# A change to a kernel

A Trainium2 kernel in Tile. Each change is traced through the code before it is run; then its result is given, and at the end why.

## The inputs

From the reference program:

~~~python
D_MODEL = 1024
BATCH = 1
SEQ = 1024
DEPTH = 2
PLE_DIM = 256
MIX_WIDTH = D_MODEL
N_GROUPS_MIX = 4
GROUP_WIDTH = MIX_WIDTH // N_GROUPS_MIX
BLOCK = 128
MLA_HEADS = 4
MLA_Q_RANK = 256
MLA_KV_RANK = 128
MLA_NOPE = 64
MLA_ROPE = 32
MLA_V = GROUP_WIDTH // MLA_HEADS
ROPE_THETA = 10000.0
HY_WIDTH = GROUP_WIDTH
HY_ORDER = 2
HY_EMB = 33
HY_BANDS = (HY_EMB - 1) // 2
HY_FILTER_HIDDEN = 64
HY_FAST_DECAY = 0.3
HY_SLOW_DECAY = 1.5
HY_TARGET = 1e-2
SWA_HEADS = 4
SWA_KV_HEADS = 2
SWA_HEAD_DIM = GROUP_WIDTH // SWA_HEADS
SWA_WINDOW = 128
SSD_D_INNER = GROUP_WIDTH
SSD_HEAD_DIM = 64
SSD_HEADS = SSD_D_INNER // SSD_HEAD_DIM
SSD_GROUPS = 2
SSD_STATE = 128
SSD_CHUNK = BLOCK
D_FF = 2816
SHORT_CONV = 3
LN_EPS = 1e-5
RMS_EPS = 1e-6
NEG_INF = -1e30
ALPHA = (2.0 * DEPTH) ** 0.25
BETA = (8.0 * DEPTH) ** -0.25
IN_WIDTH = sum(IN_SPLITS)
IN_OFFSETS = [int(v) for v in np.cumsum(IN_SPLITS)[:-1]]
kernel_name = "hybrid_parallel_group_encoder"
~~~

The reference program's inputs, by name, type and shape:

~~~text
x: float32 [1, 1024, 1024]
p: float32 [2, 1, 1024, 256]
emb_ln_g: float32 [1024]
emb_ln_b: float32 [1024]
w_in: float32 [2, 1024, 2728]
mla_q_norm: float32 [2, 256]
mla_kv_norm: float32 [2, 128]
mla_w_uq: float32 [2, 256, 384]
mla_w_ukv: float32 [2, 128, 512]
hy_conv_w: float32 [2, 3, 768]
hy_conv_b: float32 [2, 768]
hy_f_w1: float32 [2, 33, 64]
hy_f_b1: float32 [2, 64]
hy_f_freq: float32 [2, 64]
hy_f_w2: float32 [2, 64, 64]
hy_f_b2: float32 [2, 64]
hy_f_w3: float32 [2, 64, 1024]
hy_bias: float32 [2, 2, 256]
swa_sink: float32 [2, 4]
ssd_conv_w: float32 [2, 3, 768]
ssd_conv_b: float32 [2, 768]
ssd_dt_bias: float32 [2, 2, 4]
ssd_a_log: float32 [2, 2, 4]
ssd_d: float32 [2, 2, 4]
mix_norm_g: float32 [2, 1024]
w_out: float32 [2, 1024, 1024]
ln1_g: float32 [2, 1024]
ln1_b: float32 [2, 1024]
ffn_w_gate: float32 [2, 1024, 2816]
ffn_w_up: float32 [2, 1024, 2816]
ffn_conv_w: float32 [2, 3, 2816]
ffn_conv_b: float32 [2, 2816]
ffn_w_down: float32 [2, 2816, 1024]
ln2_g: float32 [2, 1024]
ln2_b: float32 [2, 1024]
ple_w_proj: float32 [2, 256, 1024]
ple_w_gate: float32 [2, 1024, 1024]
ple_b_gate: float32 [2, 1024]
ln3_g: float32 [2, 1024]
ln3_b: float32 [2, 1024]
~~~

## The kernel

This version passes the check below. Parts that the changes do not touch are left out, as marked.

~~~python
import math
from contextlib import ExitStack, contextmanager
import numpy as np
import concourse.bass as bass
import concourse.tile as tile
from concourse import mybir
from concourse._compat import with_exitstack
F32 = mybir.dt.float32
F32R = mybir.dt.float32r
AF = mybir.ActivationFunctionType
ALU = mybir.AluOpType
AX = mybir.AxisListType
PSUM = bass.MemoryType.PSUM
DRAM = bass.MemoryType.DRAM
RIGHT = "right"
L, T, D, FF = 2, 1024, 1024, 2816
NF = FF // 128
ALPHA = (2.0 * L) ** 0.25
LN_EPS, RMS_EPS = 1e-5, 1e-6
SQ2 = math.sqrt(2.0)
GAMMA = {1: 0.0, 2: SQ2, 3: -SQ2}
CHUNKS = ((0, 2), (2, 4), (4, 7), (7, 10), (10, 13), (13, 16), (16, 19), (19, 22))
C_HYC, C_SSDC, C_FFC, C_GQ, C_GKV, C_MIX, C_D, C_MLP, C_SINK, C_DTB, C_ALOG = (
    0, 24, 48, 136, 138, 139, 147, 151, 154, 158, 166)
NPP = 174
T_CQ, T_CKV, T_HY, T_SQ, T_SK, T_SV, T_Z, T_X, T_B, T_C = 0, 2, 3, 9, 11, 12, 13, 15, 17, 19
NT_IN = 21
def r(ap):
    return ap.bitcast(F32)
def interleave(*flows):
    live = [[g, 0, n] for g, n in flows]
    while live:
        f = min(live, key=lambda f: f[1] / f[2])
        try:
            next(f[0])
            f[1] += 1
        except StopIteration:
            live.remove(f)
def stagger(items):
    items, live = iter(items), []
    while True:
        new = next(items, None)
        if new is not None:
            live.append(new)
        if not live:
            return
        for g in list(live):
            if next(g, live) is live:
                live.remove(g)
        yield
def run(flow):
    for _ in flow:
        pass
class Trunk:
    def __init__(self, ctx, tc, t):
        self.ctx, self.tc, self.nc, self.t = ctx, tc, tc.nc, t
    def pool(self, st, name, bufs=1, **kw):
        return st.enter_context(self.tc.tile_pool(name=name, bufs=bufs, **({} if "space" in kw else {"reuse_waits": "tile"}), **kw))
    @contextmanager
    def in_order(self, *engines):
        traced = self.nc.cur_bb.bb.instructions
        last = traced[-1]
        yield
        start = next(k for k in reversed(range(len(traced))) if traced[k] is last) + 1
        prev = {}
        for i in traced[start:]:
            if i.engine in engines:
                if i.engine in prev:
                    self.tc.add_manual_dep(i, prev[i.engine], mybir.DependencyInfo(
                        mybir.DependencyClass.NoSync, mybir.DependencyReason.DATA), reason="in_order")
                prev[i.engine] = i.name
    def act(self, out, in_, func=AF.Copy, **kw):
        self.nc.scalar.activation(out, in_, func, **kw)
    def tt(self, out, a, b, op, eng=None):
        (eng or self.nc.vector).tensor_tensor(out, a, b, op=op)
    def stt(self, out, a, s, b, op0, op1):
        self.nc.vector.scalar_tensor_tensor(out, a, s, b, op0=op0, op1=op1)
    def split(self, hi, lo, src, eng=None):
        self.act(hi, src)
        self.tt(lo, src, r(hi), ALU.subtract, eng)
    def mm(self, out, terms):
        n = len(terms)
        for i, (a, b) in enumerate(terms):
            ins = self.nc.tensor.matmul(out, a, b, start=i == 0, stop=i == n - 1)
        return ins.ins
    @staticmethod
    def p3(ahi, alo, bhi, blo):
        return [(ahi, bhi), (ahi, blo), (alo, bhi)]
    def one(self, dt=F32):
        return self.ps1.tile([128, 512], dt, name="ps", tag="ps")
    def two(self):
        return self.ps2.tile([128, 1024], F32, name="pp", tag="pp")
    def load_w(self, src, shape, pool=None, tag="whl", eng=None, bufs=None):
        nc = self.nc
        raw = self.wp.tile(shape, F32, name="wraw", tag="wraw", bufs=2)
        nc.sync.dma_start(raw, src)
        pool = pool or self.wp
        kw = {"bufs": 4} if pool is self.wp else {"bufs": bufs} if bufs else {}
        hi = pool.tile(shape, F32R, name="wh", tag=tag, **kw)
        lo = pool.tile(shape, F32R, name="wl", tag=tag, **kw)
        self.split(hi, lo, raw, eng or nc.gpsimd)
        return hi, lo
    def new_x(self):
        ts = [[[self.xp.tile([128, 4, 512], F32R, name="x", tag="X") for _ in range(2)] for _ in range(2)] for _ in range(2)]
        return tuple([[ts[hf][kg][i] for hf in range(2)] for kg in range(2)] for i in range(2))
    @staticmethod
    def xcol(x, k, c0, n):
        return x[k // 4][c0 // 512][:, k % 4, c0 % 512:c0 % 512 + n]
# ... lines 109 to 121 left out
    def to_x_after(self, x, H, t0, t1, ins, pair=False):
        with self.tc.issue_after(ins):
            for i in range(t0, t1):
                self.to_x(x, H[i], i, pair)
    def load_ln(self, pool, g, b):
        gt = pool.tile([128, D], F32, name="lng", tag="lng", bufs=1)
        bt = pool.tile([128, D], F32, name="lnb", tag="lnb", bufs=1)
        self.nc.sync.dma_start(gt, g.to_broadcast([128, D]))
        self.nc.sync.dma_start(bt, b.to_broadcast([128, D]))
        return gt, bt
    def layer_norm(self, h, gb, eps=None, first=None):
# ... lines 133 to 135 left out
        mv = self.sm.tile([128, 2], F32, name="mv")
        nc.vector.bn_aggr(mv, st)
        nb = self.sm.tile([128, 1], F32, name="nb")
        nc.vector.tensor_scalar(nb, mv[:, 0:1], -1.0, None, op0=ALU.mult)
        rs = self.sm.tile([128, 1], F32, name="rs")
        nc.gpsimd.tensor_tensor(rs, mv[:, 1:2], self.eps_ln if eps is None else eps, op=ALU.add)
        nc.gpsimd.tensor_tensor(rs, rs, self.mhalf, op=ALU.pow)
        nc.gpsimd.tensor_tensor(nb, nb, rs, op=ALU.mult)
        def scale():
            self.act(h, h, AF.Identity, scale=rs, bias=nb)
        def affine(fast=False, halves=False):
            if not halves:
                self.tt(h, h, gb[0], ALU.mult)
            for hf in range(2):
                cs = slice(hf * 512, (hf + 1) * 512)
                eng = nc.vector if hf and fast else nc.gpsimd
                if halves:
                    self.tt(h[:, cs], h[:, cs], gb[0][:, cs], ALU.mult, eng)
                self.tt(h[:, cs], h[:, cs], gb[1][:, cs], ALU.add, eng)
        return scale, affine
    def ln_half(self, h, i, st=None):
        if st is None:
            st = self.sm.tile([128, 2, 6], F32, name="st")
        self.nc.vector.bn_stats(st[:, i, :], h[:, i * 512:(i + 1) * 512])
        return st
    def constants(self):
        nc, t = self.nc, self.t
        cp = self.pool(self.ctx, "cst")
        self.ident = cp.tile([128, 128], F32, name="ident")
        nc.sync.dma_start(self.ident, t["c_ident"])
        self.tri = cp.tile([128, 2, 128], F32, name="tri")
        nc.sync.dma_start(self.tri, t["c_tri"])
        self.mask = cp.tile([128, 2, 128], F32R, name="mask")
        nc.gpsimd.dma_start(self.mask, t["c_mask"])
        self.identr = cp.tile([128, 128], F32R, name="identr")
        nc.gpsimd.dma_start(self.identr, t["c_ident"])
        one = cp.tile([128, 1], F32, name="ones")
        nc.vector.memset(one, 1.0)
        self.ones = one.to_broadcast([128, 128])
        self.rope = cp.tile([128, 2, 8, 2, 16], F32, name="rope")
        nc.sync.dma_start(self.rope, t["c_rope"])
        self.eps_ln = cp.tile([128, 1], F32, name="eps_ln")
        nc.vector.memset(self.eps_ln, LN_EPS)
        self.eps_ln1 = cp.tile([128, 1], F32, name="eps_ln1")
        nc.vector.memset(self.eps_ln1, LN_EPS / ALPHA ** 2)
        self.zero = cp.tile([128, 1], F32, name="zero")
        nc.vector.memset(self.zero, 0.0)
        self.mhalf = cp.tile([128, 1], F32, name="mhalf")
        nc.vector.memset(self.mhalf, -0.5)
        self.pp = []
        for l in range(L):
            p = cp.tile([128, NPP], F32, name=f"pp{l}")
            nc.sync.dma_start(p, t["pp"][l])
            self.pp.append(p)
    def build(self):
# ... lines 191 to 198 left out
        self.khat = [[self.dram.tile([128, 3 if q == 0 else 2, 512], F32, name=f"khat{l}_{q}")
# ... lines 200 to 213 left out
    def embed(self, mu):
        self.hres = self.dram.tile([T, D], F32, name="hres0")
        x = self.new_x()
        with ExitStack() as st:
            hp = self.pool(st, "hp0", 8)
            hs = []
            for tt in range(8):
                hs.append(hp.tile([128, D], F32, name="h", tag="h"))
# ... lines 222 to 234 left out
    def sin_of(self, fp, out, pre):
        nc = self.nc
        k = fp.tile([64, T], F32, name="k")
        nc.vector.tensor_scalar(k, pre, 1.0 / (2 * math.pi), 12582912.0, op0=ALU.mult, op1=ALU.add)
        nc.vector.tensor_scalar(k, k, 12582912.0, None, op0=ALU.subtract)
        c1 = 6.28125
        c2 = float(np.float32(np.round((2 * math.pi - c1) * 2 ** 21) / 2 ** 21))
        c3 = 2 * math.pi - c1 - c2
        for c in (c1, c2, c3):
            self.stt(pre, k, -c, pre, ALU.mult, ALU.add)
        nc.vector.tensor_scalar(pre, pre, 3.1415925, -3.1415925, op0=ALU.min, op1=ALU.max)
        self.act(out, pre, AF.Sin)
    def filters(self, l):
        nc, t, pp = self.nc, self.t, self.pp[l]
        with ExitStack() as st:
            f1 = self.pool(st, f"f1_{l}")
            s = f1.tile([128, T], F32R, name="s")
            sr = f1.tile([128, T], F32R, name="sr")
            w3h = f1.tile([128, T], F32R, name="w3h")
            w3l = f1.tile([128, T], F32R, name="w3l")
            with ExitStack() as s0:
                f0 = self.pool(s0, f"f0_{l}")
                feat = f0.tile([33, T], F32, name="feat")
                nc.sync.dma_start(feat, t["c_feat"])
                w1 = f0.tile([33, 64], F32, name="w1")
                nc.sync.dma_start(w1, t["hy_f_w1"][l])
                w2 = f0.tile([64, 64], F32, name="w2")
                nc.sync.dma_start(w2, t["hy_f_w2"][l])
                w3 = f0.tile([128, T], F32, name="w3")
# ... lines 264 to 267 left out
                for i, w in enumerate((w1, w2)):
                    pre = f0.tile([64, T], F32, name="pre")
# ... lines 270 to 274 left out
                    hn = f0.tile([64, T], F32, name=f"hn{i}")
# ... lines 276 to 288 left out
            for n in range(2):
                cn = slice(n * 256, (n + 1) * 256)
                bias = f2.tile([1, 256], F32, name="bias")
                nc.sync.dma_start(bias, t["hy_bias"][l, :, cn])
                km = fk.tile([128, 8, 256], F32, name="km")
                kp = fk.tile([128, 8, 256], F32, name="kp")
                for tt in range(8):
                    cs = slice(tt * 128, (tt + 1) * 128)
                    dec = f2.tile([128, 2, 256], F32, name="dec")
                    nc.sync.dma_start(dec, t["c_decay"][tt])
                    hk = f2.tile([128, 2, 256], F32, name="hk")
# ... lines 300 to 310 left out
                for q, hi, lo in self.bruun(f2, fl(km), fl(kp), 256):
                    fm = self.load_f(f2, "c_fwd", q)
                    kt = f2.tile([128, 2, 256], F32, name="kt")
# ... lines 314 to 319 left out
                    if q == 0:
                        k2 = f2.tile([128, 256], F32, name="k2", bufs=1)
# ... lines 322 to 327 left out
    def load_f(self, pool, name, q):
        m = pool.tile([128, 2, 2, 256], F32R, name=name, tag=name)
        self.nc.gpsimd.dma_start(m, self.t[name][q])
        return m[:, 0], m[:, 1]
    def bruun(self, pool, zm, zp, C):
        nc = self.nc
        def B(a, i, n):
            return a[:, i * C:(i + n) * C]
        for kind in range(4):
            w = pool.tile([128, 4 * C], F32, name="l1", tag="l1")
            if kind < 2:
                self.tt(w, B(zm, 0, 4), B(zm, 4, 4), ALU.subtract if kind else ALU.add, nc.gpsimd if kind else nc.vector)
            else:
                sg = SQ2 if kind == 2 else -SQ2
                if kind == 2:
                    t0 = pool.tile([128, 2 * C], F32, name="t0", tag="l1a", bufs=1)
                    t1 = pool.tile([128, 2 * C], F32, name="t1", tag="l1b", bufs=1)
# ... lines 345 to 348 left out
            if kind:
                bt = math.sqrt(2.0 - GAMMA[kind])
                u0 = pool.tile([128, 2 * C], F32, name="u0", tag="l2t", bufs=1)
                self.tt(B(u0, 0, 1), B(w, 0, 1), B(w, 2, 1), ALU.subtract)
                self.stt(B(u0, 1, 1), B(w, 3, 1), 1.0 - GAMMA[kind], B(w, 1, 1), ALU.mult, ALU.add)
            for s in range(2):
                v = pool.tile([128, 2 * C], F32, name="v", tag="l2")
# ... lines 356 to 361 left out
                hi = pool.tile([128, 2 * C], F32R, name="rh", tag="rh")
                lo = pool.tile([128, 2 * C], F32R, name="rl", tag="rl")
                self.split(hi, lo, v, nc.vector if s else nc.gpsimd)
                yield 2 * kind + s, hi, lo
    def conv_fft(self, l, n, pool, z, feature_major, out):
        nc = self.nc
        cn = slice(n * 256, (n + 1) * 256)
        def B(a, i, k):
            return a[:, :, i * 128:(i + k) * 128] if feature_major else a[:, i * 256:(i + k) * 256]
        def new(nb, name, **kw):
            if feature_major:
                return pool.tile([128, 2, nb * 128], F32, name=name, **kw)
            return pool.tile([128, nb * 256], F32, name=name, **kw)
        def spectrum(q, hi, lo):
            fm = self.load_f(pool, "c_fwd", q)
            kt = pool.tile([128, 2, 256], F32, name="kt")
# ... lines 378 to 384 left out
            a = pool.tile([128, 2, 256], F32, name="pa")
            b = pool.tile([128, 2, 256], F32, name="pb", bufs=1)
            if q == 0:
                k2 = pool.tile([128, 256], F32, name="k2", bufs=1)
# ... lines 389 to 391 left out
            else:
                self.tt(a, zv, kt[:, 0:1, :].to_broadcast([128, 2, 256]), ALU.mult)
            self.tt(b, zv, kt[:, 1:2, :].to_broadcast([128, 2, 256]), ALU.mult)
            self.tt(a[:, 0, :], a[:, 0, :], b[:, 1, :], ALU.subtract)
            self.tt(a[:, 1, :], a[:, 1, :], b[:, 0, :], ALU.add)
            ph = pool.tile([128, 2, 256], F32R, name="ph")
            pl = pool.tile([128, 2, 256], F32R, name="pl")
# ... lines 399 to 402 left out
        def inverse(q, ph, pl):
# ... lines 404 to 423 left out
            else:
# ... lines 425 to 428 left out
                self.tt(d, first, ov, ALU.subtract)
                self.stt(B(w, 0, 1), B(d, 1, 1), -1.0 / bt, B(s, 0, 1), ALU.mult, ALU.add)
                self.stt(B(w, 1, 1), B(d, 0, 1), -(1.0 - GAMMA[kind]) / bt, B(s, 1, 1), ALU.mult, ALU.add)
                self.act(B(w, 2, 1), B(d, 1, 1), scale=-1.0 / bt)
                self.act(B(w, 3, 1), B(d, 0, 1), scale=1.0 / bt)
            polys.append(w)
            if kind == 1:
                p, qq = polys
# ... lines 437 to 441 left out
            elif kind == 3:
                p, qq = polys[2:]
                ym = st["ym"]
                for i, (src, c) in enumerate(((2, -1 / SQ2), (0, -1 / SQ2), (2, -1 / SQ2), (0, 1 / SQ2))):
                    if i == 0:
                        self.tt(B(p, 2, 2), B(p, 2, 2), B(qq, 2, 2), ALU.subtract)
                        self.tt(B(ym, 0, 2), B(ym, 0, 2), B(qq, 0, 2), ALU.add, nc.gpsimd)
                        self.tt(B(ym, 2, 2), B(ym, 2, 2), B(qq, 2, 2), ALU.add, nc.gpsimd)
                        self.tt(B(p, 0, 2), B(p, 0, 2), B(qq, 0, 2), ALU.subtract)
                    self.stt(B(ym, 2 * i, 2), B(p, src, 2), c, B(ym, 2 * i, 2), ALU.mult, ALU.add)
        ahead = None
        for q, hi, lo in self.bruun(pool, z, z, 256):
# ... lines 454 to 460 left out
    def in_start(self, l, tile_i):
        if tile_i is None:
            raw = self.wp.tile([128, 8, 64], F32, name="wraw", tag="wraw", bufs=2)
            self.nc.sync.dma_start(raw, self.t["w_krdt"][l])
            w = self.wp.tile([128, 8, 2, 64], F32R, name="wh", tag="whl", bufs=4)
            self.split(w[:, :, 0], w[:, :, 1], raw, self.nc.gpsimd)
        else:
            w = self.load_w(self.t["w_in"][l, tile_i], [128, 8, 128])
        return w, self.two()
    def in_half(self, x, w, ps, hf):
        c0 = hf * 512
        if not isinstance(w, tuple):
            return self.hl_products(ps[:, c0:c0 + 512], [(w[:, k], self.xcol(x[0], k, c0, 512), self.xcol(x[1], k, c0, 512))
                                                         for k in range(8)])
        return self.mm(ps[:, c0:c0 + 512], [t for k in range(8) for t in self.p3(
            w[0][:, k, :], w[1][:, k, :], self.xcol(x[0], k, c0, 512), self.xcol(x[1], k, c0, 512))])
    def in_proj(self, l, x, tile_i):
        w, ps = self.in_start(l, tile_i)
        for hf in range(2):
            self.in_half(x, w, ps, hf)
            if hf == 0:
                yield
        return ps
    def conv3(self, out, ps, cw):
        self.act(out, ps, AF.Identity, scale=cw[:, 1:2], bias=cw[:, 3:4])
        self.stt(out[:, 1:T], ps[:, 0:T - 1], cw[:, 0:1], out[:, 1:T], ALU.mult, ALU.add)
        self.stt(out[:, 0:T - 1], ps[:, 1:T], cw[:, 2:3], out[:, 0:T - 1], ALU.mult, ALU.add)
    def mixers(self, l, x, mu, late, st0):
        nc, t, pp, tc = self.nc, self.t, self.pp[l], self.tc
        dr = lambda n, s: self.dram.tile(s, F32, name=f"{n}{l}")
        yd = [dr(f"y{g}", [128, 2, T]) for g in range(4)]
        x2d, zd = dr("x2", [128, 2, T]), dr("z", [128, 2, T])
        qd, kd, vd, cd = dr("sq", [128, 2, T]), dr("sk", [128, T]), dr("sv", [128, T]), dr("cq", [128, 3, T])
        xbc = [dr(n, [128, 2, T]) for n in ("xs", "bs", "cs")]
        res, sw = {}, ExitStack()
        ss = self.sm.tile([128, 4, 8], F32, name="ss")
        def scalars(su, ps):
            kd40 = self.wp.tile([40, T], F32, name="wraw", tag="wraw", bufs=2)
            self.act(kd40, ps[64:104])
            self.tt(kd40, kd40, ps[0:40], ALU.add)
            pt = self.one()
            ptv = pt[:, 0:320].rearrange("p (a b) -> p a b", b=40)
            for k in range(8):
                nc.tensor.transpose(ptv[:, k, :], kd40[:, k * 128:(k + 1) * 128], self.ident[0:40, 0:40])
            kr = mu.tile([128, 8, 32], F32, name="kr")
            krt = su.tile([128, 8, 32], F32, name="krt")
            v4 = lambda a: a.rearrange("p a (b c) -> p a b c", b=2)
            self.tt(v4(kr), v4(ptv[:, :, 0:32]), self.rope[:, 0], ALU.mult)
            self.tt(v4(krt), v4(ptv[:, :, 0:32])[:, :, ::-1, :], self.rope[:, 1], ALU.mult)
            self.tt(kr, kr, krt, ALU.add)
            res["kr"] = kr
            res["scal"] = self.ssd_scalars(l, su, ptv[:, :, 32:40])
        def plain(pr, ti, dst=None, func=AF.Copy):
            ps = yield from self.in_proj(l, x, ti)
            cv = pr.tile([128, T], F32, name="cv")
            self.act(cv, ps, func)
            if dst is not None:
                nc.sync.dma_start(dst, cv)
            return cv
        def rank_norm(pr, cvs, k0):
            n = len(cvs)
            for hf in range(2):
                cs = slice(hf * 512, (hf + 1) * 512)
                sq = pr.tile([128, 512], F32, name="csq", bufs=1)
                self.act(sq, cvs[0][:, cs], AF.Square)
                if n == 2:
                    s1 = self.one()
                    self.act(s1, cvs[1][:, cs], AF.Square)
                    self.tt(sq, sq, s1, ALU.add)
                rs = self.inv_rms(sq, 128 * n)
                for j, cv in enumerate(cvs):
                    k = C_GQ + k0 + j
                    self.stt(cv[:, cs], cv[:, cs], pp[:, k:k + 1], rs, ALU.mult, ALU.mult)
            for j, cv in enumerate(cvs):
                nc.sync.dma_start(cd[:, k0 + j], cv)
        def proj(pr, su, head, v, x1):
            scalars(su, head[0][1])
            yield
            def conv(ti, c0, ps=None, silu=False):
                if ps is None:
                    ps = yield from self.in_proj(l, x, ti)
                cv = pr.tile([128, T], F32, name="cv")
                self.conv3(cv, ps, pp[:, c0:c0 + 4])
                if silu:
                    self.act(cv, cv, AF.Silu)
                return cv
            def ssd_in(i, ps=None):
                cv = yield from conv(T_X + i, C_SSDC + 4 * i, ps, True)
                nc.sync.dma_start(xbc[i // 2][:, i % 2], cv)
            def turn(cv, i):
                dst = (v, x1)[i // 2]
                for hf in range(2):
                    pt = self.one()
                    for j in range(4):
                        c0 = (hf * 4 + j) * 128
                        nc.tensor.transpose(pt[:, j * 128:(j + 1) * 128], cv[:, c0:c0 + 128], self.ident)
                    self.act(dst[:, hf * 4:hf * 4 + 4, (i % 2) * 128:(i % 2) * 128 + 128],
                             pt.rearrange("p (j c) -> p j c", j=4))
            yield from ssd_in(0, head[1][1])
            yield
            for i in range(6):
                cv = yield from conv(T_HY + i, C_HYC + 4 * i)
                if i >= 4:
                    nc.sync.dma_start(x2d[:, i - 4, :], cv)
                else:
                    turn(cv, i)
                yield
            for i in range(1, 6):
                yield from ssd_in(i)
                yield
            yield from plain(pr, T_SV, vd)
            yield
            yield from plain(pr, T_SK, kd)
            yield
            for i in range(2):
                yield from plain(pr, T_SQ + i, qd[:, i])
                yield
            ckv = yield from plain(pr, T_CKV)
            yield
            rank_norm(pr, [ckv], 2)
            cq = [(yield from plain(pr, T_CQ))]
            yield
            cq.append((yield from plain(pr, T_CQ + 1)))
            yield
            rank_norm(pr, cq, 0)
            for i in range(2):
                yield from plain(pr, T_Z + i, zd[:, i], AF.Silu)
                yield
        def hyena(st, v, x1):
            yield from self.filters(l)
            hy = self.pool(st, f"hy{l}", 2)
            flat = lambda a: a.rearrange("p a c -> p (a c)")
            o = {}
            yield from self.conv_fft(l, 0, hy, flat(v), False, o)
            for i in range(4):
                cs = slice(i * 512, (i + 1) * 512)
                self.tt(flat(v)[:, cs], o["y"][:, cs], flat(x1)[:, cs], ALU.mult, nc.gpsimd if i % 2 else nc.vector)
            x2 = hu.tile([128, 2, T], F32, name="x2", tag="x1")
            nc.sync.dma_start(x2, x2d)
            for _ in range(3):
                yield
            yield from self.conv_fft(l, 1, hy, flat(v), True, o)
            for hf in range(2):
                cs = slice(hf * 512, (hf + 1) * 512)
                self.tt(x2[:, :, cs], x2[:, :, cs], o["y"][:, :, cs], ALU.mult, nc.gpsimd if hf else nc.vector)
                nc.sync.dma_start(yd[1][:, :, cs], x2[:, :, cs])
                yield
        su = None
        with ExitStack() as ssu:
            with ExitStack() as st:
# ... lines 611 to 617 left out
                hu = self.pool(st, f"hu{l}")
                pr = self.pool(st, f"pr{l}", 2)
                v = hu.tile([128, 8, 256], F32, name="v")
                x1 = hu.tile([128, 8, 256], F32, name="x1")
                interleave((hyena(st, v, x1), 27 + 8 + 3 + 8 + 2), (proj(pr, su, head, v, x1), 42))
            m1 = self.pool(st0, f"m1_{l}")
            w2 = self.pool(sw, f"w2_{l}", 2, side=RIGHT)
            att = {}
            with ExitStack() as st:
                mc = self.pool(st, f"mc{l}", 2)
                interleave((self.ssd(l, st, res["scal"], xbc, zd, yd[3]), 44), (self.swa(l, w2, yd[2], qd, kd, vd), 32),
                           (self.mla_keys(l, mc, m1, att, cd, res["kr"]), 50))
            sw.close()
        rows, ahead = {}, {}
        def out_ahead():
            for _ in range(28):
                yield
            rows[1] = self.out_weights(l, 1, self.wp)
            for hf in range(2):
                ahead[hf] = y = self.wp.tile([128, 2, 512], F32, name="wraw", tag="wraw", bufs=2)
                nc.sync.dma_start(y, yd[1][:, :, hf * 512:(hf + 1) * 512])
                yield
                sq = m2.tile([128, 2, 512], F32, name="sq", bufs=1)
                sums = self.squares(ss, 1, hf, [y[:, j] for j in range(2)], [sq[:, j] for j in range(2)])
                yield
                sums()
        with ExitStack() as sa:
            m2 = self.pool(sa, f"m2_{l}", 2)
            interleave((self.mla(l, m2, att, yd[0]), 40), (out_ahead(), 36))
        return yd, ss, rows, ahead
    def token_sums(self, sq):
        ps = self.one()[:, 0:4]
        for j in range(4):
            self.nc.tensor.matmul(ps[:, j:j + 1], sq[:, j * 128:(j + 1) * 128], self.ones[:, 0:1], start=True, stop=True)
        return ps
    def inv_rms(self, sq, n):
        nc = self.nc
        m = self.sm.tile([128, 4], F32, name="ms")
        nc.vector.tensor_scalar(m, self.token_sums(sq), 1.0 / n, RMS_EPS, op0=ALU.mult, op1=ALU.add)
        nc.gpsimd.tensor_tensor(m, m, self.mhalf.to_broadcast([128, 4]), op=ALU.pow)
        pb = self.one()
        for j in range(4):
            nc.tensor.matmul(pb[:, j * 128:(j + 1) * 128], m[:, j:j + 1].to_broadcast([128, 128]), self.ident, start=True, stop=True)
        return pb
    def squares(self, ss, g, hf, y, sq):
        for j in range(2):
            self.act(sq[j], y[j], AF.Square)
        self.tt(sq[0], sq[0], sq[1], ALU.add, self.nc.gpsimd)
        return lambda: self.nc.vector.tensor_copy(ss[:, g, hf * 4:hf * 4 + 4], self.token_sums(sq[0]))
    def ssd_scalars(self, l, mu, dtr):
        nc, pp = self.nc, self.pp[l]
        new = lambda n: mu.tile([128, 8, 8], F32, name=n)
        bc = lambda c: pp[:, c:c + 8].unsqueeze(1).to_broadcast([128, 8, 8])
        xx, e, z, z2, dt, A = (new(n) for n in ("s_x", "s_e", "s_z", "s_z2", "s_dt", "s_A"))
        self.tt(xx, dtr, bc(C_DTB), ALU.add)
# ... lines 673 to 682 left out
        self.tt(dt, dt, z, ALU.mult)
        self.stt(dt, xx, 0.0, dt, ALU.max, ALU.add)
        ea = mu.tile([128, 8], F32, name="s_ea")
        self.act(ea, pp[:, C_ALOG:C_ALOG + 8], AF.Exp)
        self.stt(A, dt, -1.0, ea.unsqueeze(1).to_broadcast([128, 8, 8]), ALU.mult, ALU.mult)
        acs, w, dec = new("s_acs"), new("s_w"), new("s_dec")
        ps = self.one()
        pv = ps[:, 0:128].rearrange("p (i c j) -> p i c j", i=2, c=8)
        for d in range(2):
            nc.tensor.matmul(pv[:, 0, :, d * 4:d * 4 + 4], self.tri[:, d, :], A[:, :, d * 4:d * 4 + 4], start=True, stop=True)
        nc.tensor.matmul(pv[:, 1], self.ones, A, start=True, stop=True)
        self.act(acs, pv[:, 0])
        self.tt(w, pv[:, 1], acs, ALU.subtract)
# ... lines 696 to 698 left out
        dsum = mu.tile([128, 2], F32, name="dsum")
# ... lines 700 to 704 left out
    def ssd(self, l, ss, scal, xbc, zd, yd):
# ... lines 706 to 708 left out
        for j in range(3):
            pair = self.xp.tile([128, 2, T], F32, name="xbc", tag="X")
            for g in range(2):
                nc.sync.dma_start(pair[:, g], xbc[j][:, g])
                res[j, g] = pair[:, g]
        s2 = self.pool(ss, f"sq{l}", 2)
        prev, xt = [], []
        for g in range(2):
            prev.append(self.xp.tile([128, 8, 2, 128], F32, name="prev", tag="X"))
            xt.append(self.xp.tile([128, 2, 8, 128], F32R, name="xt", tag="X"))
# ... lines 719 to 721 left out
        def jv(a, c, g, n):
            return a[:, c, :].rearrange("p (d h) -> p d h", d=2)[:, :, 2 * g:2 * g + 2].unsqueeze(3).to_broadcast([128, 2, 2, n])
        def states(c, g):
            cs = slice(c * 128, (c + 1) * 128)
            xT, BT = res[0, g], res[1, g]
            pt = self.one()
            nc.tensor.transpose(pt[:, 0:128], xT[:, cs], self.ident)
            nc.tensor.transpose(pt[:, 128:256], BT[:, cs], self.ident)
            yield
            bt = [s2.tile([128, 128], F32R, name=f"bt{i}", bufs=3) for i in range(2)]
# ... lines 732 to 735 left out
            xd = s2.tile([128, 2, 2, 64], F32, name="xd")
            xv = pt[:, 0:128].rearrange("p (h d) -> p h d", h=2).unsqueeze(1)
            self.tt(xd, xv.to_broadcast([128, 2, 2, 64]), jv(w, c, g, 64), ALU.mult)
            yield
            xh = [s2.tile([128, 256], F32R, name=f"xd{i}") for i in range(2)]
# ... lines 741 to 747 left out
            for h in range(2):
                hs = slice(h * 64, h * 64 + 64)
                if c < 7:
                    self.stt(prev[g][:, c + 1, 0, hs], prev[g][:, c, 0, hs], dec[:, c, g * 2 + h:g * 2 + h + 1], ps[:, hs],
                             ALU.mult, ALU.add)
            if c == 7:
                back(g)
        def back(g):
            for c in range(7, 0, -1):
                for h in range(2):
                    j = 4 + g * 2 + h
                    hs = slice(h * 64, h * 64 + 64)
                    self.stt(prev[g][:, c - 1, 1, hs], prev[g][:, c, 1, hs], dec[:, c, j:j + 1], prev[g][:, c - 1, 1, hs],
                             ALU.mult, ALU.add)
        def output(c, g):
            cs = slice(c * 128, (c + 1) * 128)
            bh = [s2.tile([128, 128], F32R, name=f"bh{i}", bufs=3) for i in range(2)]
            ch = [s2.tile([128, 128], F32R, name=f"ch{i}", bufs=3) for i in range(2)]
# ... lines 766 to 769 left out
            Lm = s2.tile([128, 2, 2, 128], F32, name="Lm", bufs=3)
            for d in range(2):
                for h in range(2):
                    j = d * 4 + g * 2 + h
                    nc.tensor.matmul(bv[:, d, h, :], self.identr, self.mask[:, d, :], start=True, stop=False)
                    nc.tensor.matmul(bv[:, d, h, :], A[:, c, j:j + 1].to_broadcast([128, 128]), self.tri[:, d, :],
                                     start=False, stop=True)
            yield
            for d in range(2):
# ... lines 779 to 781 left out
            ph = [s2.tile([128, 256], F32R, name=f"pr{i}") for i in range(2)]
# ... lines 783 to 789 left out
            wt = s2.tile([128, 2, 128], F32, name="wt")
            self.tt(wt, Lm[:, 0], Lm[:, 1], ALU.add)
            yield
            yo = s2.tile([128, 2, 2, 64], F32, name="yo")
# ... lines 794 to 798 left out
            wh = [s2.tile([128, 256], F32R, name=f"wt{i}") for i in range(2)]
# ... lines 800 to 803 left out
            yt = s2.tile([128, 128], F32, name="yt")
# ... lines 805 to 815 left out
        yield from stagger(f(c, g) for f, c, g in items)
        for g in range(2):
            nc.sync.dma_start(res[2, g], zd[:, g, :])
            x = self.wp.tile([128, T], F32, name="wraw", tag="wraw", bufs=2)
# ... lines 820 to 823 left out
        for hf in range(2):
# ... lines 825 to 828 left out
    def hl_products(self, out, terms):
        n = len(terms)
        order = [(i, j) for i in range(n) for j in range(2)]
        order[-2:] = order[:-3:-1]
        for k, (i, j) in enumerate(order):
            v = terms[i][0]
            ins = self.nc.tensor.matmul(out[0:64] if j else out, v[:, 0, :] if j else v.rearrange("p i d -> p (i d)"), terms[i][1 + j],
                                        start=k == 0, stop=k == 2 * n - 1)
        return ins.ins
    def mla_keys(self, l, mc, m1, att, cd, kr):
        nc, t = self.nc, self.t
        V = att["V"] = m1.tile([128, 8, 4, 2, 64], F32R, name="V")
# ... lines 841 to 843 left out
        raw = self.wp.tile([128, T], F32, name="wraw", tag="wraw", bufs=2)
        nc.sync.dma_start(raw, cd[:, 2])
        ck = [self.wp.tile([128, T], F32R, name="ck", tag="whl", bufs=4) for i in range(2)]
        self.split(ck[0], ck[1], raw, nc.gpsimd)
        yield
        kT = att["kT"] = [[self.xp.tile([128, 2, T], F32R, name="kT", tag="X") for _ in range(2)] for _ in range(2)]
        def key(tt):
# ... lines 851 to 855 left out
            ks = mc.tile([128, 4, 96], F32, name="ks")
# ... lines 857 to 867 left out
        yield from stagger(key(tt) for tt in range(8))
        att["wq"] = self.load_w(t["mla_w_uq"][l].rearrange("(k p) m -> p k m", p=128), [128, 2, 384])
        att["cq"] = []
        for k in range(2):
            raw = self.wp.tile([128, T], F32, name="wraw", tag="wraw", bufs=2)
            nc.sync.dma_start(raw, cd[:, k])
            att["cq"].append(raw)
    def mla(self, l, m2, att, yd):
        nc = self.nc
        cq, V, kT, wq = (att[k] for k in ("cq", "V", "kT", "wq"))
        v4 = lambda a: a.rearrange("p a (b c) -> p a b c", b=2)
        cn = [m2.tile([128, 2, T], F32R, name=f"cn{i}", bufs=1) for i in range(2)]
# ... lines 880 to 883 left out
        def query(tt):
# ... lines 885 to 889 left out
            qs = m2.tile([128, 4, 96], F32, name="qs")
            qt = m2.tile([128, 4, 32], F32, name="qt", bufs=1)
# ... lines 892 to 901 left out
            qts[tt] = [m2.tile([96, 512], F32R, name=f"qT{i}", bufs=3) for i in range(2)]
            self.split(*qts[tt], pt[0:96])
        yield from stagger(query(tt) for tt in range(2))
        sc = 96.0 ** -0.5
        def scores(u):
# ... lines 907 to 913 left out
            mx = m2.tile([128, 1], F32, name="mx", bufs=4)
            nc.vector.reduce_max(mx, s, axis=AX.X)
            nc.vector.tensor_scalar(mx, mx, -sc, None, op0=ALU.mult)
            P = m2.tile([128, T], F32, name="P", bufs=2)
            sm = m2.tile([128, 1], F32, name="smr", bufs=4)
# ... lines 919 to 922 left out
        PT = {}
        def probs(u, P):
            qp, h, jj = u
            if jj == 0:
                PT[qp, h] = [self.xp.tile([128, 8, 256], F32R, name="PT", tag="X") for _ in range(2)]
            o = slice(jj * 128, (jj + 1) * 128)
            hi, lo = PT[qp, h]
            for kh in range(2):
                pt = self.one()
                for j in range(4):
                    c0 = (kh * 4 + j) * 128
                    nc.tensor.transpose(pt[:, j * 128:(j + 1) * 128], P[:, c0:c0 + 128], self.ident)
                self.split(hi[:, kh * 4:kh * 4 + 4, o], lo[:, kh * 4:kh * 4 + 4, o], pt.rearrange("p (j q) -> p j q", j=4))
        def values(u):
            qp, h, _ = u
            hi, lo = PT.pop((qp, h))
            po = self.one()
            self.hl_products(po[:, 0:256], [(V[:, k, h], hi[:, k, :], lo[:, k, :]) for k in range(8)])
            yt = m2.tile([64, 256], F32, name="yt")
            self.act(yt, po[64:128, 0:256])
            self.tt(yt, yt, po[0:64, 0:256], ALU.add)
            nc.sync.dma_start(yd[(h % 2) * 64:(h % 2) * 64 + 64, h // 2, qp * 256:(qp + 1) * 256], yt)
        units = [(qp, h, jj) for qp in range(4) for h in range(4) for jj in range(2)]
        Ps, ahead = {}, iter(())
        N = len(units)
# ... lines 948 to 959 left out
    def swa(self, l, w2, yd, qd, kd, vd):
        nc, t, pp = self.nc, self.t, self.pp[l]
        V = w2.tile([128, 8, 2, 2, 64], F32R, name="sV", bufs=1)
        load = lambda src: self.wp.tile([128, T], F32, name="wraw", tag="wraw", bufs=2)
        raw = load(vd)
        nc.sync.dma_start(raw, vd)
        for hf in range(2):
# ... lines 967 to 972 left out
        for kv in range(2):
            ab = w2.tile([128, 2, 384], F32, name="ab", bufs=1)
            nc.sync.dma_start(ab, t["c_alibi"][:, 2 * kv:2 * kv + 2, :])
            Q = [w2.tile([128, T], F32R, name=f"Q{h}", bufs=1) for h in range(2)]
            KH = w2.tile([128, T], F32R, name="KH", bufs=1)
            KL = w2.tile([128, T], F32R, name="KL", bufs=1)
# ... lines 979 to 990 left out
            def block(n):
# ... lines 992 to 995 left out
                mx = w2.tile([128, 2], F32, name="wmx", bufs=3)
                sm = w2.tile([128, 2], F32, name="wsm", bufs=3)
                es = w2.tile([128, 2], F32, name="wes", bufs=3)
# ... lines 999 to 1004 left out
                for h in range(2):
                    s = w2.tile([128, 384], F32, name="ws", tag=f"ws{h}", bufs=3)[:, 0:nk * 128]
# ... lines 1007 to 1019 left out
                dg = w2.tile([128, 2, 128], F32, name="wdg")
# ... lines 1021 to 1023 left out
                PT = [w2.tile([128, 3, 256], F32R, name=f"wpt{i}") for i in range(2)]
# ... lines 1025 to 1035 left out
                yt = w2.tile([64, 2, 128], F32, name="wyt")
# ... lines 1037 to 1042 left out
    def out_weights(self, l, g, pool):
        out = []
        for k in (2 * g, 2 * g + 1):
            raw = self.wp.tile([128, D], F32, name="wraw", tag="wraw", bufs=2)
            self.nc.sync.dma_start(raw, self.t["w_out"][l, k * 128:(k + 1) * 128, :])
            kw = {"tag": "whl", "bufs": 4} if pool is self.wp else {"tag": "wo"}
            hl = [pool.tile([128, D], F32R, name="wo", **kw) for _ in range(2)]
            gain = self.pp[l][:, C_MIX + k:C_MIX + k + 1]
            self.act(hl[0], raw, scale=gain)
            self.stt(hl[1], raw, gain, r(hl[0]), ALU.mult, ALU.subtract)
            out.append(hl)
        return out
    def out_proj(self, l, st, yd, ss, w, ahead):
        nc, t = self.nc, self.t
        hp = self.pool(st, f"hp{l}", 8, side=RIGHT)
        with ExitStack() as so:
# ... lines 1059 to 1062 left out
            rs = self.sm.tile([128, 4, 8], F32, name="rsg")
            def features(yn, g, hf, y=None):
                summed = y is not None
                if not summed:
                    y = rp.tile([128, 2, 512], F32, name="y")
                    nc.sync.dma_start(y, yd[g][:, :, hf * 512:(hf + 1) * 512])
                k = 2 * (g // 2)
                self.split(yn[0][hf][:, k:k + 2], yn[1][hf][:, k:k + 2], y)
                if not summed:
                    sq = sp.tile([128, 2, 512], F32, name="sq", bufs=4)
                    return self.squares(ss, g, hf, [y[:, j] for j in range(2)], [sq[:, j] for j in range(2)])
            def scales(g):
                nc.vector.tensor_scalar(rs[:, g, :], ss[:, g, :], ALPHA ** 2 / 256, ALPHA ** 2 * RMS_EPS, op0=ALU.mult, op1=ALU.add)
                nc.gpsimd.tensor_tensor(rs[:, g, :], rs[:, g, :], self.mhalf.to_broadcast([128, 8]), op=ALU.pow)
            def product(tt, g, yn):
                ts = slice((tt % 4) * 128, (tt % 4) * 128 + 128)
                for oh in range(2):
# ... lines 1080 to 1086 left out
                    else:
                        tmp = sp.tile([128, 512], F32, name="tmp")
# ... lines 1089 to 1091 left out
            def new():
                ts = [self.xp.tile([128, 4, 512], F32R, name="yn", tag="X") for _ in range(4)]
                return ts[0::2], ts[1::2]
# ... lines 1095 to 1097 left out
            H = {tt: hp.tile([128, D], F32, name="H", tag="H") for tt in (0, 4, 1, 5, 2, 6, 3, 7)}
# ... lines 1099 to 1121 left out
            x = [[self.xp.tile([128, 4, 512], F32R, name="x", tag="X") for _ in range(2)] for _ in range(2)]
            hmid = self.dram.tile([T, D], F32, name=f"hmid{l}")
            E = mybir.EngineType
            with self.in_order(E.DVE, E.Activation, E.Pool):
                pend = None
                def normed(tt, *last):
                    pend[1](*last)
                    nc.sync.dma_start(hmid[tt * 128:(tt + 1) * 128, :], H[tt])
# ... lines 1130 to 1143 left out
    def blocks(self, todo, j):
        sl = slice(j * 128, (j + 1) * 128)
        for h, ps, _ in todo:
            for k in range(4):
                self.nc.tensor.transpose(ps[:, k * 128:(k + 1) * 128], h[:, k * 128:(k + 1) * 128], self.ident)
        v = [ps.rearrange("p (k t) -> p k t", k=4) for _, ps, _ in todo]
        for i, (_, _, hl) in enumerate(todo):
            self.act(hl[0][:, :, sl], v[i])
        for i, (_, _, hl) in enumerate(todo):
            self.tt(hl[1][:, :, sl], v[i], r(hl[0][:, :, sl]), ALU.subtract)
    def rest(self, l, st, H, hp, hmid, x):
        nc, t = self.nc, self.t
        last = l == L - 1
        fd = self.dram.tile([NF, 128, T], F32, name=f"f{l}")
        self.gate_up(l, H, hp, x, fd)
        H = [hp.tile([128, D], F32, name="H", tag="H") for _ in range(8)]
# ... lines 1160 to 1165 left out
        def end2(tt):
            pend.append(self.layer_norm(H[tt], gb))
            if tt:
                pend[tt - 1][0]()
                pend[tt - 1][1]()
            if tt >= 3:
                self.to_x(x2, H[tt - 3], tt - 3, True)
            if tt == 7:
                pend[7][0]()
                pend[7][1](True)
                self.to_x(x2, H[5], 5, True)
        ed = self.dram.tile([128, 8, D], F32, name=f"ple{l}")
# ... lines 1178 to 1180 left out
        if not last:
            x3 = self.new_x()
            self.hres = self.dram.tile([T, D], F32, name=f"hres{l + 1}")
        ends = []
        def late2(i):
            self.to_x(x2, H[6 + i], 6 + i, True)
        pend3 = []
        def norm3(tt, part):
            pend3[tt][part](*[tt == 7] * part)
            if part:
                nc.sync.dma_start((t["out"] if last else self.hres)[tt * 128:(tt + 1) * 128, :], H[tt])
        def end3(tt, ins, first):
            ends.append(ins)
            pend3.append(self.layer_norm(H[tt], gb3, None, first))
            if not last and tt >= 4:
                self.to_x_after(x3, H, tt - 4, tt - 3, ends[3], True)
            if tt:
                norm3(tt - 1, 0)
                norm3(tt - 1, 1)
            if tt == 7:
                norm3(7, 0)
                norm3(7, 1)
# ... lines 1203 to 1206 left out
        def late3(ins):
            self.to_x_after(x3, H, 4, 8, ins)
            st.close()
        return x3, late3
    def gate_up(self, l, H, hp, x, fd):
        nc, t, pp = self.nc, self.t, self.pp[l]
        add, sub = ALU.add, ALU.subtract
        with ExitStack() as st:
            xq = self.pool(st, f"xq{l}", 6)
            fu = self.pool(st, f"fu{l}", 4)
            small = lambda: fu.tile([128, 512], F32, name="v", tag="v")
            big = lambda: fu.tile([128, T], F32, name="g", tag="g", bufs=2)
            B = {"11": x[0], "21": x[1]}
            def load(n, f):
                w = self.wp.tile([128, 1024], F32, name="wraw", tag="wraw", bufs=2)
                nc.sync.dma_start(w.rearrange("p (k m) -> p k m", k=8), t[n][l, f])
                return w[:, 0:512], w[:, 512:1024]
            def part(src, pool, tag, eng=None):
                w = pool.tile([128, 2, 512], F32R, name="w2", tag=tag, **({"bufs": 4} if pool is self.wp else {}))
                self.split(w[:, 0], w[:, 1], src, eng or nc.gpsimd)
                return w
            def product(w, b):
                ps = self.one()
                wh, wl = [w[:, i].rearrange("p (k m) -> p k m", k=4) for i in range(2)]
                self.mm(ps, [z for k in range(4) for z in self.p3(wh[:, k], wl[:, k], b[0][:, k], b[1][:, k])])
                return ps
            def first(w1, w2):
                v1, c11 = small(), fu.tile([128, 512], F32, name="u", tag="u")
                self.act(v1, product(part(w1, self.wp, "whl"), B["11"]))
                def second():
                    self.tt(c11, product(a12, B["21"]), v1, add)
                    return c11
                a12 = part(w2, self.wp, "whl")
                return v1, second
            def feature(f, last, start=None):
# ... lines 1242 to 1244 left out
                s1 = fu.tile([128, 512], F32, name="s", tag="s", bufs=1)
# ... lines 1246 to 1267 left out
                c12 = fu.tile([128, 512], F32, name="u", tag="u")
                self.tt(c12, product(w4, B["22"]), u4, add)
                return f, g, c11, c12
            def gated(f, g, *cc):
                tg = big()
                self.conv3(tg, g, pp[:, C_FFC + 4 * f:C_FFC + 4 * f + 4])
                self.act(tg, tg, AF.Silu)
                for hf, c in enumerate(cc):
                    cs = slice(hf * 512, (hf + 1) * 512)
                    self.tt(c, c, tg[:, cs], ALU.mult, nc.gpsimd if hf else nc.vector)
                    nc.sync.dma_start(fd[f][:, cs], c)
# ... lines 1279 to 1282 left out
            for n in ("22", "t1", "t2", "t3", "t4"):
                B[n] = [xq.tile([128, 4, 512], F32R, name="xq", tag="q") if n in ("t2", "t3", "t4") else
                        self.xp.tile([128, 4, 512], F32R, name="x", tag="X") for _ in range(2)]
# ... lines 1286 to 1302 left out
    def down(self, l, fd, H, end, ed):
        nc, t, pp = self.nc, self.t, self.pp[l]
        with ExitStack() as st:
# ... lines 1306 to 1310 left out
                def part(ps, tt, oh, i0, i1):
                    ts, os_ = slice(tt * 128, (tt + 1) * 128), slice(oh * 512, (oh + 1) * 512)
                    terms = [z for i in range(i0, i1) for z in self.p3(
                        ff[i][0][:, ts], ff[i][1][:, ts], dn[i][0][:, os_], dn[i][1][:, os_])]
                    for i, (u, v) in enumerate(terms):
                        nc.tensor.matmul(ps, u, v, start=i0 == 0 and i == 0, stop=i1 == len(ff) and i == len(terms) - 1)
# ... lines 1317 to 1334 left out
            for ch, (f0, f1) in enumerate(CHUNKS):
                ff, dn = [], []
                for f in range(f0, f1):
                    raw = self.wp.tile([128, T], F32, name="wraw", tag="wraw", bufs=2)
                    nc.sync.dma_start(raw, fd[f])
                    hl = self.xp.tile([128, 2, T], F32R, name="F", tag="X")
# ... lines 1341 to 1346 left out
    def ple_proj(self, l, pool, big, ed):
        nc, t = self.nc, self.t
        wq = [self.load_w(t["ple_w_proj"][l, k * 128:(k + 1) * 128, :], [128, D]) for k in range(2)]
        def prepare(tt):
            pr = pool.tile([128, 256], F32, name="pr")
            nc.sync.dma_start(pr, t["p"][l, tt * 128:(tt + 1) * 128, :])
            pt = self.one()
            for k in range(2):
                nc.tensor.transpose(pt[:, k * 128:(k + 1) * 128], pr[:, k * 128:(k + 1) * 128], self.ident)
            pT = [pool.tile([128, 256], F32R, name=f"pT{i}") for i in range(2)]
            self.split(*pT, pt[:, 0:256])
            return pT
        new = prepare(0)
        for tt in range(8):
# ... lines 1361 to 1363 left out
            e = big.tile([128, D], F32, name="tg")
# ... lines 1365 to 1372 left out
    def ple(self, l, x, H, ed, late, end):
        nc, t = self.nc, self.t
        xh, xl = x
        with ExitStack() as st:
            p2 = self.pool(st, f"p2{l}", 2)
            wp = self.pool(st, f"pw{l}", 11)
            bg = p2.tile([128, D], F32, name="bg", bufs=1)
            E = mybir.EngineType
            nc.sync.dma_start(bg, t["ple_b_gate"][l].to_broadcast([128, D]))
            for oh in range(2):
# ... lines 1383 to 1388 left out
                with self.in_order(*[E.DVE, E.Activation, E.Pool][:3 * oh]):
                    for tt in range(8):
                        e = p2.tile([128, 512], F32, name="e2")
# ... lines 1392 to 1397 left out
                        sg = p2.tile([128, 512], F32, name="sg")
# ... lines 1399 to 1407 left out
def trunk_kernel(ctx, tc, t):
    Trunk(ctx, tc, t).build()
# ... lines 1410 to 1451 left out
    def parts(ms):
        a = np.stack(ms).reshape(8, 2, 128, 256).transpose(0, 2, 1, 3)
        a = np.ascontiguousarray(a).astype(np.float32)
        hi = ((a.view(np.uint32) + np.uint32(0x800)) & np.uint32(0xFFFFF000)).view(np.float32)
        return np.ascontiguousarray(np.stack([hi, a - hi], 2))
    c["c_fwd"], c["c_inv"] = parts(fw), parts(iv)
    return c
def _layout(a):
    f = np.float32
    A = {k: np.asarray(v) for k, v in a.items()}
# ... lines 1462 to 1478 left out
    pp = np.zeros((L, 128, NPP), f)
    def conv(c0, w, b, n):
        k = np.concatenate([w, b[:, None, :]], 1)
        pp[:, :, c0:c0 + 4 * n] = k.reshape(L, 4, n, 128).transpose(0, 3, 2, 1).reshape(L, 128, 4 * n)
# ... lines 1483 to 1496 left out
def kernel(**inputs):
# ... lines 1498 to 1501 left out
    for name, a in {**_layout(inputs), **_constants()}.items():
        a = np.ascontiguousarray(a)
        arrays[f"in_{name}_dram"] = a
        aps[name] = nc.dram_tensor(f"in_{name}_dram", a.shape, mybir.dt.from_np(a.dtype), kind="ExternalInput").ap()
    aps["out"] = nc.dram_tensor("out_0_dram", (T, D), F32, kind="ExternalOutput").ap()
# ... lines 1507 to 1511 left out
~~~

## The check

Each version is built for the chip and then run in the instruction-level simulator with its race detector on. The run must end, and the outputs must be finite and agree with the reference within bounds. A version can fail by a data race, a semaphore race, a deadlock, NaN or inf, wrong values, a read of memory that it has not written, or a refusal by the build. The simulator fills memory that was never written with NaN and refuses most reads of bytes that still belong to an earlier tile. Tile gives a tile its slot at its first write; tiles of one tag take their slots in the order in which the code first writes them, while other ready work may be reordered; a deadlock over slots is found when the kernel is built.

## Change 1, to the kernel above

~~~diff
--- before.py
+++ after.py
@@ -517,8 +517,17 @@
             if dst is not None:
                 nc.sync.dma_start(dst, cv)
             return cv
+        def beside(other, flow):
+            while True:
+                try:
+                    next(flow)
+                except StopIteration as end:
+                    return end.value
+                next(other, None)
+                yield
         def rank_norm(pr, cvs, k0):
             n = len(cvs)
+            rs = []
             for hf in range(2):
                 cs = slice(hf * 512, (hf + 1) * 512)
                 sq = pr.tile([128, 512], F32, name="csq", bufs=1)
@@ -527,12 +536,16 @@
                     s1 = self.one()
                     self.act(s1, cvs[1][:, cs], AF.Square)
                     self.tt(sq, sq, s1, ALU.add)
-                rs = self.inv_rms(sq, 128 * n)
+                rs.append(self.inv_rms(sq, 128 * n))
+                yield
+            for hf in range(2):
+                cs = slice(hf * 512, (hf + 1) * 512)
+                pb = rs[hf]()
                 for j, cv in enumerate(cvs):
                     k = C_GQ + k0 + j
-                    self.stt(cv[:, cs], cv[:, cs], pp[:, k:k + 1], rs, ALU.mult, ALU.mult)
-            for j, cv in enumerate(cvs):
-                nc.sync.dma_start(cd[:, k0 + j], cv)
+                    self.stt(cv[:, cs], cv[:, cs], pp[:, k:k + 1], pb, ALU.mult, ALU.mult)
+                    nc.sync.dma_start(cd[:, k0 + j, cs], cv[:, cs])
+                yield
         def proj(pr, su, head, v, x1):
             scalars(su, head[0][1])
             yield
@@ -577,15 +590,19 @@
                 yield
             ckv = yield from plain(pr, T_CKV)
             yield
-            rank_norm(pr, [ckv], 2)
-            cq = [(yield from plain(pr, T_CQ))]
-            yield
+            norm = rank_norm(pr, [ckv], 2)
+            next(norm)
+            cq = [(yield from beside(norm, plain(pr, T_CQ)))]
+            yield
+            next(norm)
             cq.append((yield from plain(pr, T_CQ + 1)))
             yield
-            rank_norm(pr, cq, 0)
+            norm = rank_norm(pr, cq, 0)
+            next(norm)
             for i in range(2):
-                yield from plain(pr, T_Z + i, zd[:, i], AF.Silu)
-                yield
+                yield from beside(norm, plain(pr, T_Z + i, zd[:, i], AF.Silu))
+                yield
+                next(norm, None)
         def hyena(st, v, x1):
             yield from self.filters(l)
             hy = self.pool(st, f"hy{l}", 2)
@@ -655,10 +672,12 @@
         m = self.sm.tile([128, 4], F32, name="ms")
         nc.vector.tensor_scalar(m, self.token_sums(sq), 1.0 / n, RMS_EPS, op0=ALU.mult, op1=ALU.add)
         nc.gpsimd.tensor_tensor(m, m, self.mhalf.to_broadcast([128, 4]), op=ALU.pow)
-        pb = self.one()
-        for j in range(4):
-            nc.tensor.matmul(pb[:, j * 128:(j + 1) * 128], m[:, j:j + 1].to_broadcast([128, 128]), self.ident, start=True, stop=True)
-        return pb
+        def spread():
+            pb = self.one()
+            for j in range(4):
+                nc.tensor.matmul(pb[:, j * 128:(j + 1) * 128], m[:, j:j + 1].to_broadcast([128, 128]), self.ident, start=True, stop=True)
+            return pb
+        return spread
     def squares(self, ss, g, hf, y, sq):
         for j in range(2):
             self.act(sq[j], y[j], AF.Square)
~~~

### Trace

1. The diff, hunk by hunk.
   - `beside(other, flow)` is a new generator that advances `other` once for each yield of `flow`.
   - `rank_norm` becomes a generator. A first loop builds the statistics per half and stores a callable in `rs`. A second loop calls it, scales `cv[:, cs]` in place and stores `cd[:, k0 + j, cs]`. It touches tags `csq`, `cv`, `ps`, `ms` and the DRAM tile `cd`.
   - `proj` drives two of these generators by hand with `next(norm)` and `beside`, around the `T_CQ`, `T_CQ + 1` and `T_Z` projections.
   - `inv_rms` returns `spread`, so the PSUM tile `pb` and its four matmuls are traced only when `spread()` is called.

2. Are the operands of the moved instructions legal? `spread` writes `pb`, a [128, 512] F32 tile, by four matmuls of 128 columns. That is 2048 bytes, one bank, and each matmul covers its own columns with `start=True, stop=True`. The Trainium skill's PSUM page says `first_mm` clears the written-bits of the bank, not its data, so the four independent outputs survive. The `stt` reads `cv` from SBUF and `pb` from PSUM, which is one PSUM tensor input, within that page's limit for VectorE. This closes.

3. Is the callable bound correctly? `m` is a local of each `inv_rms` call, so `rs[0]` and `rs[1]` hold different `ms` tiles. `inv_rms` is called in the printed code only from `rank_norm`, and the new code does call the result: `pb = rs[hf]()`. Two `ms` tiles are live at once where one was before. The buffer count of pool `sm` is set in left-out lines of `build`. The `spread` matmuls read `m` after the Pool `pow`, and Tile tracks that dependency. No fault is seen here.

4. Yields of `rank_norm`, counted by hand. The first loop yields after hf=0 (stop 1) and hf=1 (stop 2). The second loop scales and stores hf=0, then yields (stop 3), and scales and stores hf=1, then yields (stop 4). A fifth `next` ends it. The stores of half h therefore need stop 3 + h.

5. Yields of `plain`: `in_proj` yields only under `if hf == 0`, so `plain` yields once and then returns `cv`. Inside `beside`, the first trip runs `next(flow)` to that yield, then `next(other, None)`, then yields. On the second trip `next(flow)` raises StopIteration and `beside` returns `end.value`. Each `beside` advances the norm exactly once.

6. The second norm, over `cq` with k0=0. `next(norm)` reaches stop 1. For i=0, `beside` reaches stop 2 and `next(norm, None)` reaches stop 3, which stores columns 0–511 of `cd[:, 0]` and `cd[:, 1]`. For i=1, `beside` reaches stop 4, storing columns 512–1023. The last `next(norm, None)` ends the generator. All of `cd[:, 0:2]` is written.

7. The first norm, over `[ckv]` with k0=2. `next(norm)` reaches stop 1: statistics of columns 0–511. `beside(norm, plain(pr, T_CQ))` reaches stop 2: statistics of columns 512–1023. After the `yield`, `next(norm)` reaches stop 3: columns 0–511 are scaled and `cd[:, 2, 0:512]` is stored. The next line is `cq.append((yield from plain(pr, T_CQ + 1)))`, without `beside`. Then `norm = rank_norm(pr, cq, 0)` rebinds the name, and the old generator is dropped at stop 3. Does anything else advance it? No: `norm` is local to `proj`, and the only holder was the earlier `beside`, which has returned.

8. What is lost: for hf=1, `rs[1]()`, the `stt` on `cv[:, 512:1024]` and the store of `cd[:, 2, 512:1024]` are never traced. The old code stored the whole row with `nc.sync.dma_start(cd[:, k0 + j], cv)`, and that line is removed. Could another line write those bytes? `cd` comes from `dr("cq", [128, 3, T])`, and in the printed code only `rank_norm` writes it. `mla_keys` and `mla` take rows from it or from tiles loaded from it.

9. Who reads them: `mla_keys` has `raw = self.wp.tile([128, T], ...)` and `nc.sync.dma_start(raw, cd[:, 2])`, all 1024 columns. On layer 0 columns 512–1023 are bytes of a fresh DRAM tile that nothing wrote, 128 × 512 floats. They go into `self.split(ck[0], ck[1], raw, nc.gpsimd)` and on to the keys and V for tokens 512–1023. No synchronisation closes this, since there is no producer.

10. Slots of tag `cv`, pool `pr` with 2 buffers. `ckv` takes one slot and `cq[0]` the other. The `cv` of `T_CQ + 1` takes `ckv`'s slot after stop 3, the last traced access to `ckv`, so that closes. For the second norm, `cq[0]` and `cq[1]` hold both slots while the `cv` of `T_Z` is first written before stops 3 and 4 in the code. Can that cycle? The `cv` of `T_Z` waits for `cq[0]`, whose last accesses are at stop 4, traced after the first half product of `T_Z + 1`. Those accesses need a `ps` tile and `ms`, not the new `cv`, so the scheduler may run them ahead. `T_Z + 1`'s product needs a second `pp` slot while `T_Z` still holds one, and its weight pair fits beside the other in the 4 buffers of `whl`. The `pp` buffer count and the PSUM use in `inverse` are left out, so a slot deadlock at build stays possible but is not shown.

11. `csq` has `bufs=1` and is read by `token_sums` inside the same stop. Its second use waits on those matmuls, which depend on nothing later. This closes.

12. Weighing. The missing half store of `cd[:, 2]` is certain on every schedule and both layers, and is met first at the load in `mla_keys` of layer 0. The unproven `cv`/`pp` slot cycle would show earlier, at build, but depends on unseen counts. Were the unwritten bytes to pass the load unnoticed, the same fault would appear as NaN in the split. The forecast is a read of memory that was never written.

Verdict before the run: it reads memory that it has not written, or goes out of bounds (chance of passing: 3 in 100).

### Result

The version produced NaN or inf.

~~~text
NonfiniteError: cq0_408 has 65536 nan elements, 50%
~~~

## Trying a fix

Steps 7 to 9 found it. `cq0_408` is the layer 0 DRAM tile `cd`; 65536 is 128 × 512, the unstored half of `cd[:, 2]`, and 50% fits its 128 × 1024 row. The first norm needs one more advance, before `T_CQ + 1` writes its `cv`.

~~~diff
--- before.py
+++ after.py
@@ -596,5 +596,5 @@
             yield
             next(norm)
-            cq.append((yield from plain(pr, T_CQ + 1)))
+            cq.append((yield from beside(norm, plain(pr, T_CQ + 1))))
             yield
             norm = rank_norm(pr, cq, 0)
~~~

`beside` brings the first norm to stop 4, so columns 512–1023 of `cd[:, 2]` are stored before the `cv` of `T_CQ + 1` is written and before `norm` is rebound. The yield count of `proj` stays. One more `ps` tile and a later reader of `rs[1]`'s `ms` shift slot order slightly; since the failing version was built with the tighter second norm, a deadlock is unlikely. A later hidden fault remains the main risk. Chance of passing: 88 in 100.

The patched version passed the check.

The run confirms that the one missing advance was the whole failure; it was not run on a chip. The patch cures the fault, keeps the split norm and gives up no overlap of the change. "needs one more advance, before `T_CQ + 1` writes its `cv`" asks too much: the advance has to come before `norm` is rebound, and the second norm reaches stops 3 and 4 after a later `cv` write. A later advance of the first norm was not run.

## Why change 1 failed

The rule comes from the code: a generator emits only what its `next` calls reach. Before the change `rank_norm` was a plain function, so one call traced both halves and then the store of the whole row.

A chip would be harmed too: the instructions are missing, so the load would fetch whatever the DRAM held. Not run.

The trace in hindsight. The forecast had the right fault but not the kind reported: step 12 and the verdict named a read of unwritten memory, and the result is NaN or inf. Step 7 decided the fault, and step 9 gave its size. The message words the unwritten bytes as NaN and names the DRAM tile, not a result of the split.

Step 9's reach into keys and V rests on left-out lines of `mla_keys`. Step 10's doubt about a `cv`/`pp` deadlock rested on unseen counts. The result settles it for the failing version, since the build finished. The patched version keeps the same order in the second norm, and it passed too.

To carry over. When a function becomes a generator that is advanced by hand between other work, count its yields against every `next` on each use, and check that it has reached its last instruction before its result is read and before nothing holds it any longer. It need not be exhausted: the patched first norm stays at stop 4, with nothing left to emit.
